# A change to a kernel

A Trainium2 kernel in Tile. Each change is traced through the code before it is run; then its result is given, and at the end why.

## The inputs

From the reference program:

~~~python
D_MODEL = 1024
BATCH = 1
SEQ = 256
DEPTH = 2
GRID_W = 64
CTX_LEN = 256
N_BRANCH = 3
MLA_HEADS = 8
MLA_Q_RANK = 384
MLA_KV_RANK = 256
MLA_NOPE = 64
MLA_ROPE = 32
MLA_V = 64
DIFF_HEADS = 4
DIFF_QK = 64
DIFF_V = 128
RET_HEADS = 4
RET_K = 64
RET_V = 128
RET_CHUNK = 128
BRANCH_W = 512
D_FF = 2816
N_MOD = 9
ROPE_BASE = 10000.0
Q_BLOCK = 128
EPS = 1e-6
PROJ_SIZES = (MLA_Q_RANK, MLA_KV_RANK, MLA_ROPE,
              DIFF_HEADS * 2 * DIFF_QK, DIFF_HEADS * 2 * DIFF_QK, DIFF_HEADS * DIFF_V,
              RET_HEADS * RET_K, RET_HEADS * RET_K, RET_HEADS * RET_V, RET_HEADS * RET_V,
              N_BRANCH * D_MODEL)
PROJ_DIM = sum(PROJ_SIZES)
kernel_name = 'hybrid_mla_diff_retention_trunk'
_drawn_inputs = setup_inputs
def setup_inputs(seed: int = 0) -> dict:
    key = jax.random.key(seed)
    ks = jax.random.split(key, 26)
    f32 = jnp.float32
    d, nl = D_MODEL, DEPTH
    def nrm(i, shape, scale):
        return jax.random.normal(ks[i], shape, f32) * scale
    def gain(i, shape):
        return 1.0 + 0.02 * jax.random.normal(ks[i], shape, f32)
    base_decay = jnp.log(-jnp.log1p(-jnp.exp2(-5.0 - jnp.arange(RET_HEADS, dtype=f32))))
    return {
        'x': nrm(0, (BATCH, SEQ, d), 1.0),
        'c': nrm(1, (BATCH, d), 1.0),
        'ctx': nrm(2, (BATCH, CTX_LEN, d), 1.0),
        'c_ctx': nrm(3, (d,), 1.0),
        'ada_w': nrm(4, (nl, d, N_MOD * d), 0.5 * d ** -0.5),
        'ada_b': nrm(5, (nl, N_MOD * d), 0.02),
        'norm_gain': gain(6, (nl, 3, d)),
        'ffn1_w1': nrm(7, (nl, d, D_FF), d ** -0.5),
        'ffn1_w3': nrm(8, (nl, d, D_FF), d ** -0.5),
        'ffn1_w2': nrm(9, (nl, D_FF, d), D_FF ** -0.5),
        'ffn2_w1': nrm(10, (nl, d, D_FF), d ** -0.5),
        'ffn2_w3': nrm(11, (nl, d, D_FF), d ** -0.5),
        'ffn2_w2': nrm(12, (nl, D_FF, d), D_FF ** -0.5),
        'w_in': nrm(13, (nl, d, PROJ_DIM), d ** -0.5),
        'mla_q_norm': gain(14, (nl, MLA_Q_RANK)),
        'mla_w_qb': nrm(15, (nl, MLA_Q_RANK, MLA_HEADS * (MLA_NOPE + MLA_ROPE)), MLA_Q_RANK ** -0.5),
        'mla_kv_norm': gain(16, (nl, MLA_KV_RANK)),
        'mla_w_kvb': nrm(17, (nl, MLA_KV_RANK, MLA_HEADS * (MLA_NOPE + MLA_V)), MLA_KV_RANK ** -0.5),
        'diff_lambda': nrm(18, (nl, 4, DIFF_QK), 0.1),
        'diff_norm': gain(19, (nl, DIFF_V)),
        'ret_decay': base_decay + 0.05 * jax.random.normal(ks[20], (nl, 2, RET_HEADS), f32),
        'ret_norm': gain(21, (nl, RET_V)),
        'w_branch': nrm(22, (nl, N_BRANCH, BRANCH_W, d), BRANCH_W ** -0.5),
        'w_out': nrm(23, (nl, d, d), d ** -0.5),
        'final_norm': gain(24, (d,)),
    }
def setup_inputs(seed=0):
    import zlib
    import numpy as np
    out = dict(_drawn_inputs(seed))
    spreads = {}
    factors = {'norm_gain': 5.802,
     'mla_q_norm': 8.0,
     'mla_kv_norm': 8.0,
     'diff_norm': 54.358,
     'ret_norm': 8.0,
     'final_norm': 8.084}
    for name, (base, spread) in spreads.items():
        noise = np.random.default_rng([zlib.crc32(name.encode()), seed]).standard_normal(out[name].shape)
        drawn = base * np.exp(spread * noise) if base else spread * noise
        out[name] = jnp.asarray(drawn.astype(out[name].dtype))
    for name, factor in factors.items():
        out[name] = (out[name] * factor).astype(out[name].dtype)
    return out
~~~

## The kernel

This version passes the check below. Parts that the changes do not touch are left out, as marked.

~~~python
import heapq
import math
from collections import deque
from contextlib import ExitStack
import numpy as np
import concourse.bacc as bacc
import concourse.bass as bass
import concourse.tile as tile
from concourse import bass_utils, mybir
F32 = mybir.dt.float32
F32R = mybir.dt.float32r
BF16 = mybir.dt.bfloat16
# ... lines 13 to 16 left out
D = 1024
KD = 8
SEQ = 256
CTX = 256
T = SEQ + CTX
DEPTH = 2
DFF = 2816
NFF = DFF // 128
FF_GROUPS = ((0, 8), (8, 15), (15, 22))
NMOD = 9
EPS = 1e-6
# ... lines 28 to 37 stand in the diff
SM_GAIN = 0
SM_ADAB = 24
SM_QN = SM_ADAB + 72
SM_KVN = SM_QN + 3
SM_DN = SM_KVN + 2
SM_RN = SM_DN + 1
SM_DEC = SM_RN + 1
SM_LAM = SM_DEC + 8
SM_FIN = SM_LAM + 256
SM_W = SM_FIN + 8
FM_DIFF_Q, FM_DIFF_K, FM_RET_Q, FM_RET_K, FM_RET_G, FM_P0, FM_P1, FM_GATE = 0, 4, 8, 10, 12, 16, 19, 21
# ... lines 49 to 53 left out
class Builder:
    TAGS = {"sq": ("a", 2, T), "mod": ("a", 2, T), "silu": ("b", 2, T), "th": ("b", 2, T), "on": ("b", 2, T),
            "gg": ("c", 3, T), "PT": ("c", 3, T), "junk": ("c", 3, T), "P": ("p", 4, T), "acc": ("acc", 2, T), "tail": ("b", 2, T),
            "kctx": ("kc", 1, T), "krope": ("kc", 1, T), "diag": ("diag", 2, 128), "zr": ("d", 2, SEQ),
            "kd": ("d", 2, SEQ), "rt": ("e", 2, SEQ), "state": ("e", 2, SEQ),
            "lamj": ("diag", 2, 128)}
    def __init__(self, ctx, tc, a):
# ... lines 61 to 64 left out
        self.qkv = mk("qkv", 16)
# ... lines 66 to 73 left out
        self.ps_o = mk("ps_o", 1, space=bass.MemoryType.PSUM)
        self.dp = mk("dp", 2, space=bass.MemoryType.DRAM)
        self.clock = {"pe": 0.0, "dve": 0.0, "act": 0.0}
# ... lines 77 to 79 left out
        self.fillq = deque()
        self.adaq = iter(())
        self.owed = 0.0
    def tick(self, ns):
        self.clock["pe"] += ns
        if self.busy:
            return
        while self.events and self.events[0][0] <= self.clock["pe"]:
            self.fire()
    def fire(self):
        t, _, fn = heapq.heappop(self.events)
# ... lines 91 to 94 left out
    def at(self, t, fn):
        heapq.heappush(self.events, (max(t, self.clock["pe"]), self.seq, fn))
        self.seq += 1
    def est(self, eng, ns, after):
        self.clock[eng] = max(self.clock[eng], after) + ns * 1.2 + 60
# ... lines 100 to 115 left out
    def until(self, cond):
        while not cond():
            if not self.advance():
                raise RuntimeError("nothing left to do")
# ... lines 120 to 125 left out
    def drain(self, fills=False):
        while self.events or (fills and self.fillq):
            self.advance()
# ... lines 129 to 132 left out
    def pair(self, name, dt=F32R, pool=None):
        return (pool or self.qkv).tile([128, 2, T], dt, tag="pair", name=name)
    def mm_bank(self):
        return self.ps_mm.tile([128, T], F32, tag="mm", name="mm")
    def s_bank(self):
        return self.ps_s.tile([128, T], F32, tag="s", name="s")
    def t_bank(self):
        return self.ps_t.tile([128, T], F32, tag="t", name="t")
    def o_bank(self):
        return self.ps_o.tile([128, T], F32, tag="o", name="o")
    def tmp(self, name, dt=F32):
        tag, bufs, w = self.TAGS[name]
        return self.tp.tile([128, w * (2 if dt == BF16 else 1)], dt, tag=tag, name=name, bufs=bufs)
    def small(self, w, tag, bufs=3):
        return self.sp.tile([128, w], F32, tag=tag, name=tag, bufs=bufs)
    def unit(self, src, n=1024, big=False, pool=False):
        nc = self.nc
        raw = self.rawp.tile([128, 1024], F32, tag="raw", name="raw")
        nc.sync.dma_start(raw[:, :n], src)
        if big:
            hi, lo = (self.qkv.tile([128, 1024], F32R, tag="pair", name="wx") for _ in range(2))
        else:
            hi, lo = (self.wp.tile([128, 1024], F32R, tag=g, name=g) for g in ("whi", "wlo"))
        nc.scalar.copy(hi[:, :n], raw[:, :n])
        eng = nc.gpsimd if pool else nc.vector
        eng.tensor_tensor(out=lo[:, :n], in0=raw[:, :n], in1=hi[:, :n].bitcast(F32), op=ALU.subtract)
        return hi, lo
    def mm(self, out, lhsT, rhs, start=True, stop=True):
        self.nc.tensor.matmul(out, lhsT=lhsT, rhs=rhs, start=start, stop=stop)
        return max(214.0, out.shape[-1] * 1.67)
# ... lines 163 to 168 left out
    def gemm(self, out, w, acts, cols, m=128, off=0):
# ... lines 170 to 179 left out
    def run(self, g):
        for _ in g:
            pass
    def consts(self):
# ... lines 184 to 186 left out
        self.crow = [self.qkv.tile([128, 1024], F32, tag="pair", name="cond") for _ in range(2)]
        for s in range(2):
            nc.scalar.dma_start(self.crow[s][0:1, :], a["cvec"][s])
        self.ident = cb[:, CB_ID:CB_ID + 128]
        self.ones = cp.tile([128, 128], F32, name="ones")
# ... lines 192 to 195 left out
        self.sm = [cp.tile([128, SM_W], F32, name=f"sm{l}") for l in range(DEPTH)]
# ... lines 197 to 201 left out
        self.xT = []
# ... lines 203 to 213 left out
    def cond(self):
# ... lines 215 to 220 left out
                t = self.qkv.tile([128, 1024], F32, tag="pair", name="cond")
# ... lines 222 to 232 left out
    def ada_dot(self, l, m, k, raw, cond, streams):
        junk = self.tmp("junk", BF16)
        for s in streams:
            self.nc.vector.scalar_tensor_tensor(out=junk, in0=raw, scalar=1.0, in1=cond[s], op0=ALU.mult, op1=ALU.mult,
                                                accum_out=self.mods[l][:, s, m, k:k + 1])
    def ada(self, l, mods, cond):
        nc, a = self.nc, self.a
        M, sm = self.mods[l], self.sm[l]
        self.araw = [self.qkv.tile([128, 1024], F32, tag="pair", name="araw") for _ in range(2)]
# ... lines 242 to 268 left out
    def sumsq(self, acc, chunk, cols, first, tail=None):
        nc = self.nc
        if tail is not None:
            nc.scalar.activation(tail[:, cols], chunk[:, cols], AF.Square)
        elif first:
            nc.scalar.activation(acc[:, cols], chunk[:, cols], AF.Square)
        else:
            sq = self.tmp("sq")
            nc.scalar.activation(sq[:, cols], chunk[:, cols], AF.Square)
            nc.vector.tensor_tensor(out=acc[:, cols], in0=acc[:, cols], in1=sq[:, cols], op=ALU.add)
    def rstd(self, sums, n, scale, tag):
        nc = self.nc
        ms = self.small(4, "ms")
        nc.vector.tensor_scalar(out=ms[:, :n], in0=sums, scalar1=scale, scalar2=EPS, op0=ALU.mult, op1=ALU.add)
        r = self.small(4, tag)
        nc.gpsimd.tensor_tensor(out=r[:, :n], in0=ms[:, :n], in1=self.neghalf[:, :n], op=ALU.pow)
        return r
    def norm_chain(self, acc, nfeat, cols, apply, lag=1300, tail=None):
        nc = self.nc
        n = (cols.stop - cols.start) // 128
        def sums():
            st = self.t_bank()
            c = 0.0
            for b in range(n):
                o = cols.start + b * 128
                c += self.mm(st[:, b:b + 1], acc[:, o:o + 128], self.ones[:, 0:1], True, tail is None)
                if tail is not None:
                    c += self.mm(st[:, b:b + 1], tail[:, o:o + 128], self.ones[:, 0:1], False, True)
            self.tick(c)
            r = self.rstd(st[:, :n], n, 1.0 / nfeat, "rstd")
            dg = []
            for b in range(n):
                d = self.tmp("diag")
                nc.vector.tensor_scalar_mul(d, self.ident, r[:, b:b + 1])
                dg.append(d)
            self.at(self.clock["pe"] + 2000, lambda: bcast(dg))
        def bcast(dg):
            R = self.t_bank()
            c = 0.0
            for b, d in enumerate(dg):
                c += self.mm(R[:, b * 128:(b + 1) * 128], self.ones, d)
            self.tick(c)
            apply(R)
        self.at(self.clock["pe"] + lag, sums)
    def modulate(self, out, chunk, R, gs, sh, cols):
        nc = self.nc
        n = cols.stop - cols.start
        t = self.tmp("mod")
        nc.vector.scalar_tensor_tensor(out=t[:, :n], in0=chunk[:, cols], scalar=gs, in1=R[:, :n],
                                       op0=ALU.mult, op1=ALU.mult)
        hi, lo = out[:, 0, cols], out[:, 1, cols]
        if sh is None:
            nc.scalar.copy(hi, t[:, :n])
            nc.vector.tensor_tensor(out=lo, in0=t[:, :n], in1=hi.bitcast(F32), op=ALU.subtract)
        else:
            self.last_act = nc.scalar.activation(hi, t[:, :n], AF.Identity, bias=sh).ins
            nc.vector.scalar_tensor_tensor(out=lo, in0=t[:, :n], scalar=sh, in1=hi.bitcast(F32),
                                           op0=ALU.add, op1=ALU.subtract)
    def split(self, out, src, cols):
        nc = self.nc
        hi, lo = out[:, 0, cols], out[:, 1, cols]
        nc.scalar.copy(hi, src[:, cols])
        nc.vector.tensor_tensor(out=lo, in0=src[:, cols], in1=hi.bitcast(F32), op=ALU.subtract)
# ... lines 332 to 345 stand in the diff
        tail = self.tmp("tail") if acc is not None else None
        def evac(c, ps, s, hc):
            nc.vector.scalar_tensor_tensor(out=self.xT[c][:, hc], in0=ps[:, hc], scalar=self.mods[l][:, s, gm, c:c + 1],
# ... lines 349 to 354 stand in the diff
        for k, p in enumerate(acts if nfirst else ()):
            kw = slice(k * 128, (k + 1) * 128)
            for (hi, lo), ps in zip(ws, pss):
                self.tick(self.mm3(ps[:, cols], hi[:, kw], lo[:, kw], p[:, 0, cols], p[:, 1, cols], k == 0, k == KD - 1))
        for c in range(KD - ns):
            if c < nfirst:
                ps = pss[c]
            else:
                w = getw(c)
                ps = self.mm_bank()
                self.run(self.gemm(ps, w, acts, cols))
            for s, hc in halves:
                evac(c, ps, s, hc)
            if gm != 5 and after is None:
                self.hook(HOOK[1])
            if c == 2 and pre is not None:
                pre(0)
        if ns:
            last = range(KD - ns, KD)
            ws = [getw(c) for c in last]
            pre(1)
            banks = [self.mm_bank() for _ in last]
            for s, hc in halves:
                for w, ps, c in zip(ws, banks, last):
                    self.run(self.gemm(ps, w, acts, hc))
                    evac(c, ps, s, hc)
                after(s, hc, tail)
        elif after:
            pre(1)
            for s, hc in halves:
                after(s, hc, tail)
    def first_units(self, srcs):
        got = []
        def pre(i):
            if i == 0:
                got.extend(self.unit(x, big=True) for x in srcs[:2])
            else:
                got.extend(self.unit(x) for x in srcs[2:])
        return got, pre
    def ff_evac(self, pa, pb, cols):
        nc = self.nc
        t = self.tmp("silu")
        nc.scalar.activation(t[:, cols], pa[:, cols], AF.Silu)
        gg = self.tmp("gg")
        nc.vector.tensor_tensor(out=gg[:, cols], in0=t[:, cols], in1=pb[:, cols], op=ALU.mult)
        gt = self.pair("g")
        self.split(gt, gg, cols)
# ... lines 402 to 408 stand in the diff
        start = []
# ... lines 410 to 418 stand in the diff
                        c += self.mm3(ps[:, hc], hi[:, ws], lo[:, ws], h[k][:, 0, hc], h[k][:, 1, hc],
                                      k == 0, k == KD - 1)
                    self.tick(c)
            start = [self.ff_evac(banks[2 * f], banks[2 * f + 1], cols) for f in range(2)]
            self.hook(3)
        else:
            start = begun
        h = self.hn
        for gi, (f0, f1) in enumerate(FF_GROUPS):
            gts = start
            start = []
            for f in range(f0 + len(gts), f1):
                wa = self.unit(a["w13"][l, i, f, 0])
                wb = self.unit(a["w13"][l, i, f, 1])
                pa, pb = self.mm_bank(), self.s_bank()
                self.run(self.gemm(pa, wa, h, cols))
                self.run(self.gemm(pb, wb, h, cols))
                gts.append(self.ff_evac(pa, pb, cols))
                self.hook(HOOK[0])
            ng = f1 - f0
# ... lines 439 to 445 stand in the diff
        M, sm = self.mods[0], self.sm[0]
        warm = self.t_bank()
        for _ in range(12):
            self.mm(warm[:, 0:128], self.ones, self.ones)
        nc.scalar.activation(self.ct, self.ct, AF.Silu)
        acc = self.tmp("acc")
        for k in range(KD):
            self.sumsq(acc, self.xT[k], slice(0, T), k == 0)
        cond = self.cond()
        ab1 = self.small(KD, "ab1", 1)
        nc.vector.tensor_scalar_add(ab1, sm[:, SM_ADAB + KD:SM_ADAB + 2 * KD], 1.0)
        st = self.t_bank()
        for b in range(4):
            self.mm(st[:, b:b + 1], acc[:, b * 128:(b + 1) * 128], self.ones[:, 0:1])
        r = self.rstd(st[:, :4], 4, 1.0 / D, "rstd")
        R = self.t_bank()
        dg = self.tmp("on")
        for b in range(4):
            nc.vector.tensor_scalar_mul(dg[:, b * 128:(b + 1) * 128], self.ident, r[:, b:b + 1])
        self.hn = h = [self.pair("h", pool=self.hp) for _ in range(KD)]
        banks = [self.mm_bank(), self.s_bank(), self.mm_bank(), self.s_bank(), self.mm_bank(), self.o_bank()]
        mp = self.t_bank()
        def ada(k):
            raw, raw1 = (self.qkv.tile([128, 1024], F32, tag="pair", name="raw1") for _ in range(2))
# ... lines 470 to 480 stand in the diff
        ws = [ada(0)]
        for b in range(4):
            bs = slice(b * 128, (b + 1) * 128)
            self.mm(R[:, bs], self.ones, dg[:, bs])
        ws.append(ada(1))
        for k in range(KD):
            for s, cols in ((0, HX), (1, HC)):
                self.modulate(h[k], self.xT[k], R[:, cols], self.gs[0][:, s, 0, k:k + 1], M[:, s, 0, k:k + 1], cols)
            w = ws.pop(0)
            for j, ps in enumerate(banks):
                c = slice(j * 128, (j + 1) * 128)
                self.mm3(ps, w[0][:, c], w[1][:, c], h[k][:, 0, :], h[k][:, 1, :], k == 0, k == KD - 1)
            if k + 2 < KD:
                ws.append(ada(k + 2))
        self.adaq = self.ada(0, range(2, NMOD), cond)
        return [self.ff_evac(banks[2 * f], banks[2 * f + 1], slice(0, T)) for f in range(3)]
    def ret_tables(self, l):
        nc = self.nc
        sm = self.sm[l]
        lg = self.sp.tile([128, 8], F32, tag="lg", name="lg", bufs=1)
        nc.scalar.activation(lg, sm[:, SM_DEC:SM_DEC + 8], AF.Exp)
# ... lines 502 to 512 left out
    def ret_masks(self):
        nc, a = self.nc, self.a
        M = [self.pair("mask", F32) for _ in range(2)]
        rf, rb = (self.rawp.tile([128, 1024], F32, tag="raw", name="rel") for _ in range(2))
# ... lines 517 to 527 left out
    def lam(self, l, linit):
# ... lines 529 to 532 left out
        for i in range(2):
            nc.vector.scalar_tensor_tensor(out=j, in0=dl[:, 128 * i:128 * i + 64], scalar=1.0,
                                           in1=dl[:, 128 * i + 64:128 * i + 128], op0=ALU.mult, op1=ALU.mult,
# ... lines 536 to 542 left out
        nc.vector.tensor_scalar_mul(g[:, 0:1], self.sm[l][:, SM_DN:SM_DN + 1], 1.0 - linit)
        nc.vector.tensor_scalar_mul(g[:, 1:2], self.sm[l][:, SM_RN:SM_RN + 1], 0.5)
        self.neglam, self.pgain = n, g
    def rope(self, dst, ps, rows, first, rot, cos, sin, ncols, extra=None):
        nc = self.nc
        r = slice(0, rows)
        f = slice(first, rows)
        z = self.tmp("zr")
        nc.scalar.copy(z[r], ps[r, HX])
        if ncols > SEQ:
            nc.scalar.copy(dst[r, HC], ps[r, HC])
        def turn():
            rp = self.t_bank()
            self.tick(self.mm(rp[r, HX], self.cb[r, rot:rot + rows], z[r]))
            t = self.tmp("rt")
            nc.vector.tensor_tensor(out=t[f], in0=rp[f, HX], in1=self.cb[f, sin:sin + SEQ], op=ALU.mult)
            nc.vector.tensor_tensor(out=z[f], in0=z[f], in1=self.cb[f, cos:cos + SEQ], op=ALU.mult)
            nc.vector.tensor_tensor(out=dst[f, HX], in0=z[f], in1=t[f], op=ALU.add)
            if extra is not None:
                extra()
        self.at(self.clock["pe"] + 1200, turn)
    def fm_proj(self, l, u, h, ncols):
        w = self.unit(self.a["win"][l, u])
        ps = self.mm_bank()
        yield from self.gemm(ps, w, h, slice(0, ncols))
        return ps
    def v_proj(self, l, j, h, halves, first=None):
        nc = self.nc
        out = [self.pair("v", F32) for _ in range(2)]
        banks = [self.mm_bank(), self.mm_bank(), self.s_bank(), self.s_bank()]
# ... lines 573 to 579 stand in the diff
                if first is not None:
                    hi, lo = first[u]
                else:
# ... lines 583 to 588 stand in the diff
                        t = slice(tb * 128, (tb + 1) * 128)
                        c += self.mm3(banks[tb], h[k][:, 0, t], h[k][:, 1, t], hi[:, ws], lo[:, ws], k == 0, k == KD - 1)
                    self.tick(c)
            for tb in tbs:
                if tb % 2:
                    nc.scalar.copy(out[tb // 2][:, tb % 2, :], banks[tb])
                else:
                    nc.vector.tensor_copy(out[tb // 2][:, tb % 2, :], banks[tb])
        return out
    def diff_proj(self, l, h, nq):
        self.dqk = []
        for hd in range(4):
            qk = self.pair("dqk", F32)
            for i, (base, n) in enumerate(((FM_DIFF_Q, nq), (FM_DIFF_K, T))):
                ps = yield from self.fm_proj(l, base + hd, h, n)
                self.rope(qk[:, i, :], ps, 128, 0, CB_RD, CB_DC, CB_DS, n)
            self.dqk.append(qk)
    def ret_proj(self, l, h, nq):
        nc = self.nc
        self.rqk, self.rg = [], []
        self.kctx = self.tmp("kctx")
        def kctx(qk, c):
            def go():
                tk = self.t_bank()
                for b in range(2):
                    nc.tensor.transpose(tk[:, b * 128:(b + 1) * 128], qk[:, 1, SEQ + b * 128:SEQ + (b + 1) * 128],
                                        self.ident)
                self.tick(214)
                kv = self.kctx.rearrange("p (b f) -> p b f", b=2)[:, :, c * 128:(c + 1) * 128]
                nc.vector.tensor_copy(kv, tk[:, 0:256].rearrange("p (b f) -> p b f", b=2))
            return go
        for c in range(2):
            qk = self.pair("rqk", F32)
            for i, (base, n) in enumerate(((FM_RET_Q, nq), (FM_RET_K, T))):
                ps = yield from self.fm_proj(l, base + c, h, n)
                self.rope(qk[:, i, :], ps, 128, 0, CB_RR, CB_RC, CB_RS, n, kctx(qk, c) if i else None)
            self.rqk.append(qk)
# ... lines 626 to 673 left out
    def diff_attn(self, l, nqb, gap):
        nc = self.nc
        scale = 64 ** -0.5
# ... lines 677 to 679 left out
        nq = nqb * 128
# ... lines 681 to 696 left out
        def unit(hd, qb, st):
# ... lines 698 to 744 left out
            def fin(on):
                w = nqb * 128
                yt = self.back(on, nqb)
                yp = self.pair("y")
                hi, lo = yp[:, 0, :w], yp[:, 1, :w]
                nc.scalar.activation(hi, yt[:, :w], AF.Copy, scale=self.pgain[:, 0:1])
                nc.vector.scalar_tensor_tensor(out=lo, in0=yt[:, :w], scalar=self.pgain[:, 0:1], in1=hi.bitcast(F32),
                                               op0=ALU.mult, op1=ALU.subtract)
                y[hd] = yp
# ... lines 754 to 756 left out
        for hd in range(4):
            st = {}
# ... lines 759 to 771 left out
    def ret_attn(self, l, nqb, gap):
# ... lines 773 to 776 left out
        def unit(hd):
# ... lines 778 to 801 left out
            def inner():
# ... lines 803 to 819 left out
                self.tick(cst)
                self.at(self.est("act", 600, self.clock["pe"]), lambda: cross(on))
            def cross(on):
                sq = self.t_bank()
                cst = 0.0
                for qb in range(2):
                    cst += self.mm(sq[:, qb * 256:(qb + 1) * 256], qk[r, 0, qb * 128:(qb + 1) * 128], state[r, :])
                self.tick(cst)
                for qb in range(2):
                    for d in range(2):
                        qs = slice(qb * 128, (qb + 1) * 128)
                        nc.vector.scalar_tensor_tensor(out=on[:, qs],
                                                       in0=sq[:, qb * 256 + d * 128:qb * 256 + (d + 1) * 128],
                                                       scalar=self.dec[:, 2 * d, hd, qb:qb + 1], in1=on[:, qs],
                                                       op0=ALU.mult, op1=ALU.add)
                ss = self.small(4, "ss4")
                oj = self.tmp("sq")
                for q in range(nqb):
                    qs = slice(q * 128, (q + 1) * 128)
                    nc.scalar.activation(oj[:, qs], on[:, qs], AF.Square, accum_out=ss[:, q:q + 1])
                t = self.est("act", 250 * nqb, self.est("dve", 900, self.clock["pe"]))
                self.row_norm(on, ss, nqb)
                self.at(self.est("dve", 900, t + 1300), lambda: fin(on))
            def fin(on):
                yt = self.back(on, nqb)
                yf = self.tmp("gg")
                nc.vector.scalar_tensor_tensor(out=yf[:, :w], in0=yt[:, :w], scalar=self.pgain[:, 1:2],
                                               in1=self.rg[c][:, hd % 2, :w], op0=ALU.mult, op1=ALU.mult)
                yp = self.pair("y")
                self.split(yp, yf, slice(0, w))
                y[hd] = yp
                left[0] -= 1
            self.at(ta, inner)
        for hd in range(4):
            self.until(lambda: left[0] < 2)
            left[0] += 1
            unit(hd)
            self.tick(0)
# ... lines 858 to 885 stand in the diff
        self.rope(kr, ps, 96, 64, CB_RM, CB_MC, CB_MS, T)
    def mla_v(self, l):
        nc = self.nc
        hi, lo = self.unit(self.a["wkvv"][l])
        p1 = self.pn[0]
        self.mv = [self.pair("mv", F32) for _ in range(2)]
        for tb in range(4):
            ps = self.mm_bank()
            t = slice(tb * 128, (tb + 1) * 128)
            c = 0.0
            for k in range(2):
                ws = slice(k * BW, (k + 1) * BW)
                c += self.mm3(ps, p1[k][:, 0, t], p1[k][:, 1, t], hi[:, ws], lo[:, ws], k == 0, k == 1)
            self.tick(c)
            if tb % 2:
                nc.scalar.copy(self.mv[tb // 2][:, tb % 2, :], ps)
            else:
                nc.vector.tensor_copy(self.mv[tb // 2][:, tb % 2, :], ps)
    def mla_rope(self, l, nq):
        self.qrope = self.pair("qrope", F32)
        for c in range(2):
            w = self.unit(self.a["wqr"][l, c], 384)
            ps = self.mm_bank()
            yield from self.gemm(ps, w, self.pn[1], slice(0, nq))
            self.rope(self.qrope[:, c, :], ps, 128, 0, CB_RM, CB_MC, CB_MS, nq)
    def mla_heads(self, l, nq, pr):
        nc, a = self.nc, self.a
        w = self.unit(a["wqk"][l, pr], 640)
        qk = [self.pair("mqk", F32) for _ in range(2)]
        for j, (act, off, n) in enumerate(((self.pn[0], 384, T), (self.pn[1], 0, nq))):
            ps = self.mm_bank()
            yield from self.gemm(ps, w, act, slice(0, n), off=off)
# ... lines 918 to 927 left out
        def done():
            self.mqk[pr] = qk
        self.at(self.clock["pe"] + 2500, done)
    def mla_attn(self, l, h, nq, nqb, gap):
        nc = self.nc
        scale = 96 ** -0.5
# ... lines 934 to 936 left out
        def unit(pr, qb, st):
# ... lines 938 to 984 left out
        for pr in range(4):
            nxt = self.mla_heads(l, nq, pr + 1) if pr < 3 else iter(())
            st = {}
# ... lines 988 to 1012 left out
    def merge(self, l, br, y, h, nq, first):
# ... lines 1014 to 1016 left out
        if first:
            self.acc = [None] * KD
        if last:
            self.hacc = []
        for c in range(KD):
            if last:
                th = self.th[c // 2][:, c % 2, :]
            else:
                th = self.tmp("th")
                yield from self.gate(l, br * KD + c, h, nq, th[:, cols])
            if c % 2 == 0:
                wy = self.unit(a["wbr"][l, br, c // 2])
            py = self.mm_bank()
            yield from self.gemm(py, wy, y, cols, off=(c % 2) * 512)
            if first:
                self.acc[c] = self.xp.tile([128, T], F32, tag="x", name="acc")
                nc.vector.scalar_tensor_tensor(out=self.acc[c][:, cols], in0=th[:, cols], scalar=1.0, in1=py[:, cols],
                                               op0=ALU.add, op1=ALU.mult)
            else:
                t = self.tmp("gg")
                nc.vector.scalar_tensor_tensor(out=t[:, cols], in0=th[:, cols], scalar=1.0, in1=py[:, cols],
                                               op0=ALU.add, op1=ALU.mult)
                nc.vector.tensor_tensor(out=self.acc[c][:, cols], in0=self.acc[c][:, cols], in1=t[:, cols], op=ALU.add)
            if last:
                hp = self.pair("hacc", pool=self.hp)
                self.split(hp, self.acc[c], cols)
                self.hacc.append(hp)
    def mixer(self, l, nq, first, spill, acc, after, pre):
        nc, a = self.nc, self.a
        nqb = nq // 128
        halves = ((0, HX), (1, HC))
        self.dv = self.v_proj(l, 0, None, halves, first)
        h = self.hn
        for k in range(KD):
            nc.gpsimd.dma_start(spill[k][:, 0:nq], self.xT[k][:, 0:nq])
        with self.tc.issue_after(self.last_act):
            self.lam(l, 0.8 - 0.6 * math.exp(-0.3 * l))
        self.run(self.diff_proj(l, h, nq))
        self.rv = self.v_proj(l, 1, h, ((None, slice(0, T)),))
# ... lines 1056 to 1069 stand in the diff
        self.run(self.mla_rope(l, nq))
        self.mqk = {}
        self.run(self.mla_heads(l, nq, 0))
        self.drain(True)
        self.th = []
        ymla = self.mla_attn(l, h, nq, nqb, GAP_MLA)
        self.drain(True)
        self.run(self.merge(l, 0, ymla, None, nq, False))
        self.xT = []
        for k in range(KD):
            t = self.xp.tile([128, T], F32, tag="x", name="x")
            nc.gpsimd.dma_start(t[:, 0:nq], spill[k][:, 0:nq])
# ... lines 1082 to 1087 stand in the diff
        self.consts()
        self.load_x()
        begun = self.startup()
        self.late_consts()
        spills = [self.dp.tile([KD, 128, T], F32, name=f"spill{l}", tag=f"spill{l}", bufs=1) for l in range(DEPTH)]
        first = None
        for l in range(DEPTH):
            last = l == DEPTH - 1
            halves = both[:1] if last else both
            acc = self.tmp("acc")
            nxt, pre = self.first_units([a["wv"][l, 0, u] for u in range(4)])
            self.ffn(l, 0, both, first, acc, lambda *v: self.start_norm(l, 1, acc, *v), pre, begun)
            begun = None
            self.run(self.adaq)
            acc2 = self.tmp("acc")
            first, pre = self.first_units(self.ff_units(l, 1))
            self.mixer(l, SEQ if last else T, nxt, spills[l], acc2,
                       lambda *v: self.start_norm(l, 2, acc2, *v), pre)
            if not last:
                self.adaq = self.ada(l + 1, range(NMOD), self.cond())
# ... lines 1108 to 1127 stand in the diff
def _consts():
    f = np.float32
    cb = np.zeros((128, CB_W), f)
    cb[:, CB_ID:CB_ID + 128] = np.eye(128, dtype=f)
    def rot(base, rows, dim, first=0):
        h = dim // 2
        for s in range(first, rows, dim):
            for i in range(h):
                cb[s + i + h, base + s + i] = -1.0
                cb[s + i, base + s + i + h] = 1.0
# ... lines 1138 to 1140 left out
    t = np.arange(SEQ)
    row, col = (t // GRID_W).astype(f), (t % GRID_W).astype(f)
    def table(d, pos):
        inv = (f(ROPE_BASE) ** (-np.arange(0, d, 2, dtype=f) / f(d))).astype(f)
        ang = (pos.astype(f)[:, None] * inv[None, :]).astype(f)
        c, s = np.cos(ang).T, np.sin(ang).T
        return np.concatenate([c, c]), np.concatenate([s, s])
    for j in range(4):
        c, s = table(32, row if j % 2 == 0 else col)
        cb[32 * j:32 * j + 32, CB_DC:CB_DC + SEQ] = c
        cb[32 * j:32 * j + 32, CB_DS:CB_DS + SEQ] = s
    for j in range(2):
        c, s = table(64, t)
        cb[64 * j:64 * j + 64, CB_RC:CB_RC + SEQ] = c
        cb[64 * j:64 * j + 64, CB_RS:CB_RS + SEQ] = s
    for j in range(8):
        c, s = table(16, row if j % 2 == 0 else col)
        cb[16 * j:16 * j + 16, CB_MC:CB_MC + SEQ] = c
        cb[16 * j:16 * j + 16, CB_MS:CB_MS + SEQ] = s
    pos = np.arange(SEQ, dtype=f).reshape(2, 128).T
    cb[:, CB_POS:CB_POS + 2] = pos + 1
    cb[:, CB_POS + 2:CB_POS + 4] = SEQ - 1 - pos
    cb[:, CB_POS + 4:CB_POS + 6] = SEQ - pos
# ... lines 1164 to 1180 left out
def _layout(i):
# ... lines 1182 to 1201 left out
    z = np.zeros((L, D, 64), w.dtype)
    g["wkr"] = _cols(np.concatenate([z, p[2]], 2), 96)[:, 0]
    v = np.stack([p[5], p[8]], 1)
    g["wv"] = np.ascontiguousarray(v.reshape(L, 2, 4, 2, 128, 512).transpose(0, 1, 2, 4, 3, 5)).reshape(L, 2, 4, 128, 1024)
    kvb = i["mla_w_kvb"].reshape(L, 256, 8, 128)
    kn = np.ascontiguousarray(kvb[..., :64]).reshape(L, 256, 512)
    kv = np.ascontiguousarray(kvb[..., 64:]).reshape(L, 2, 128, 512)
    kn = _cols(kn, 128)
    g["wkvv"] = np.ascontiguousarray(kv.transpose(0, 2, 1, 3)).reshape(L, 128, 1024)
    qb = i["mla_w_qb"].reshape(L, 384, 8, 96)
    qn = _cols(np.ascontiguousarray(qb[..., :64]).reshape(L, 384, 512), 128)
    g["wqr"] = _cols(np.ascontiguousarray(qb[..., 64:]).reshape(L, 384, 256), 128)
    g["wqk"] = np.concatenate([qn, kn], 3)
    wb = _cols(i["w_branch"], 128)
    wb = wb[:, [0, 1, 2]].reshape(L, 3, 4, 2, 128, 512).transpose(0, 1, 2, 4, 3, 5)
    g["wbr"] = np.ascontiguousarray(wb).reshape(L, 3, 4, 128, 1024)
    g["wout"] = _cols(i["w_out"], 128)
    sm = []
    for l in range(L):
        rep = lambda v: np.repeat(np.asarray(v).reshape(1, -1), 128, 0)
        sm.append(np.concatenate([
# ... lines 1223 to 1225 left out
            rep(i["ret_decay"][l]), rep(i["diff_lambda"][l]), _fm(i["final_norm"])], 1))
    g["smalls"] = np.ascontiguousarray(np.stack(sm))
    g["consts"], g["rel"] = _consts()
    return g
def kernel(**inputs):
    inputs = {k: np.asarray(v) for k, v in inputs.items()}
    g = _layout(inputs)
    nc = bacc.Bacc("TRN2", target_bir_lowering=False, num_devices=1)
    a, arrays = {}, {}
    for n, v in g.items():
# ... lines 1236 to 1247 stand in the diff
~~~

## The check

Each version is built for the chip and then run in the instruction-level simulator with its race detector on. The run must end, and the outputs must be finite and agree with the reference within bounds. A version can fail by a data race, a semaphore race, a deadlock, NaN or inf, wrong values, a read of memory that it has not written, or a refusal by the build. The simulator fills memory that was never written with NaN and refuses most reads of bytes that still belong to an earlier tile. Tile gives a tile its slot at its first write; tiles of one tag take their slots in the order in which the code first writes them, while other ready work may be reordered; a deadlock over slots is found when the kernel is built.

## Change 1, to the kernel above

~~~diff
--- before.py
+++ after.py
@@ -28,10 +28,11 @@
 GRID_W = 64
 ROPE_BASE = 10000.0
 BW = 512
-GAP_DIFF = 600
+GAP_DIFF = (700, 1500)
 GAP_RET = 4000
 GAP_MLA = 2600
-LAG = (1500, 6500)
+LAG = (1500, 3000)
+STEP = 700
 HOOK = (2.2, 0.9)
 HX = slice(0, SEQ)
 HC = slice(SEQ, T)
@@ -332,14 +333,17 @@
     def start_norm(self, l, j, acc, s, cols, tail):
         if s == 0:
             self.hn = [self.pair("h", pool=self.hp) for _ in range(KD)]
-            self.hready = set()
+            self.hready = [0, 0]
         def apply(R):
-            for k in range(KD):
+            def one(k):
                 self.modulate(self.hn[k], self.xT[k], R, self.gs[l][:, s, j, k:k + 1],
                               self.mods[l][:, s, 3 * j, k:k + 1], cols)
-            self.hready.add(s)
+                self.hready[s] = k + 1
+                if k + 1 < KD:
+                    self.at(self.clock["pe"] + STEP, lambda: one(k + 1))
+            one(0)
         self.norm_chain(acc, D, cols, apply, LAG[s], tail)
-    def out_phase(self, getw, acts, l, gm, halves, acc, after, pre):
+    def out_phase(self, getw, acts, l, gm, halves, acc, after, pre, each=None):
         nc = self.nc
         cols = slice(halves[0][1].start, halves[-1][1].stop)
         ns = 3 if len(halves) == 2 and after else 0
@@ -349,6 +353,8 @@
                                            in1=self.xT[c][:, hc], op0=ALU.mult, op1=ALU.add)
             if acc is not None:
                 self.sumsq(acc, self.xT[c], hc, c == 0, tail if c == KD - 1 else None)
+            if each is not None:
+                each(c)
         nfirst = 2 if gm == 5 else 0
         ws = [getw(c) for c in range(nfirst)]
         pss = [self.mm_bank() for _ in ws]
@@ -402,7 +408,7 @@
         return gt
     def ff_units(self, l, i):
         return [self.a["w13"][l, i, f, j] for f in range(2) for j in range(2)]
-    def ffn(self, l, i, halves, first, acc, after, pre, begun=None):
+    def ffn(self, l, i, halves, first, acc, after, pre, begun=None, each=None):
         nc, a = self.nc, self.a
         cols = slice(halves[0][1].start, halves[-1][1].stop)
         gm = 2 if i == 0 else 8
@@ -410,9 +416,9 @@
         if begun is None:
             banks = [self.mm_bank(), self.s_bank(), self.mm_bank(), self.s_bank()]
             for s, hc in halves:
-                self.until(lambda: s in self.hready)
                 h = self.hn
                 for k in range(KD):
+                    self.until(lambda: self.hready[s] > k)
                     c = 0.0
                     for (hi, lo), ps in zip(first, banks):
                         ws = slice(k * 128, (k + 1) * 128)
@@ -439,7 +445,7 @@
             w2 = a["w2a"][l, i] if gi == 0 else a["w2b"][l, i, gi - 1]
             end = gi == len(FF_GROUPS) - 1
             self.out_phase(lambda c: self.unit(w2[c], ng * 128), gts, l, gm, halves,
-                           acc if end else None, after if end else None, pre if end else None)
+                           acc if end else None, after if end else None, pre if end else None, each if end else None)
     def startup(self):
         nc, a = self.nc, self.a
         l = 0
@@ -470,11 +476,11 @@
             nc.sync.dma_start(raw, a["ada0"][k])
             nc.sync.dma_start(raw1, a["ada"][0, 1, k])
             w = self.unit(a["wst"][k], 768, pool=True)
+            self.ada_dot(0, 1, k, raw1, cond, (0, 1))
             for j in range(KD):
                 self.mm(mp[:, 2 * k:2 * k + 2], raw[:, j * 128:(j + 1) * 128], self.ct[:, j, :], j == 0, j == KD - 1)
             nc.vector.tensor_scalar(out=M[:, :, 0, k], in0=mp[:, 2 * k:2 * k + 2],
                                     scalar1=sm[:, SM_ADAB + k:SM_ADAB + k + 1], scalar2=None, op0=ALU.add)
-            self.ada_dot(0, 1, k, raw1, cond, (0, 1))
             nc.vector.tensor_scalar(out=self.gs[0][:, :, 0, k], in0=M[:, :, 1, k], scalar1=ab1[:, k:k + 1],
                                     scalar2=sm[:, SM_GAIN + k:SM_GAIN + k + 1], op0=ALU.add, op1=ALU.mult)
             return w
@@ -573,7 +579,6 @@
         units = first
         for s, hc in halves:
             if first is not None:
-                self.until(lambda: s in self.hready)
                 h = self.hn
             tbs = range(hc.start // 128, hc.stop // 128)
             for u in range(4):
@@ -583,6 +588,8 @@
                     hi, lo = self.unit(self.a["wv"][l, j, u])
                 for i in range(2):
                     k = 2 * u + i
+                    if first is not None:
+                        self.until(lambda: self.hready[s] > k)
                     ws = slice(i * BW, (i + 1) * BW)
                     c = 0.0
                     for tb in tbs:
@@ -858,28 +865,29 @@
             self.gap(gap)
         self.until(lambda: all(v is not None for v in y))
         return y
-    def mla_proj(self, l, h, nq):
-        nc, a = self.nc, self.a
-        sm = self.sm[l]
-        self.pn = [None, None]
-        for j, (base, n, nch, gcol) in enumerate(((FM_P1, T, 2, SM_KVN), (FM_P0, nq, 3, SM_QN))):
-            acc = self.tmp("acc")
-            raws = []
-            for i in range(nch):
-                ps = yield from self.fm_proj(l, base + i, h, n)
-                if i % 2 == 0:
-                    zt = self.pair("z", F32)
-                z = zt[:, i % 2, :]
-                nc.scalar.copy(z[:, :n], ps[:, :n])
-                self.sumsq(acc, z, slice(0, n), i == 0)
-                raws.append(z)
-            def apply(R, j=j, raws=raws, n=n, gcol=gcol):
-                pn = [self.pair("pn") for _ in raws]
-                for i, z in enumerate(raws):
-                    self.modulate(pn[i], z, R, sm[:, gcol + i:gcol + i + 1], None, slice(0, n))
-                self.pn[j] = pn
-            self.norm_chain(acc, 128 * nch, slice(0, n), apply, 2500)
-        w = self.unit(a["wkr"][l], 768)
+    def mla_norm(self, l, h, j, base, n, nch, gcol):
+        nc, sm = self.nc, self.sm[l]
+        acc = self.tmp("acc")
+        raws = []
+        for i in range(nch):
+            ps = yield from self.fm_proj(l, base + i, h, n)
+            if i % 2 == 0:
+                zt = self.pair("z", F32)
+            z = zt[:, i % 2, :]
+            nc.scalar.copy(z[:, :n], ps[:, :n])
+            self.sumsq(acc, z, slice(0, n), i == 0)
+            raws.append(z)
+        def apply(R):
+            pn = [self.pair("pn") for _ in raws]
+            for i, z in enumerate(raws):
+                self.modulate(pn[i], z, R, sm[:, gcol + i:gcol + i + 1], None, slice(0, n))
+            self.pn[j] = pn
+        self.norm_chain(acc, 128 * nch, slice(0, n), apply, 2500)
+    def mla_p1(self, l, h, nq):
+        yield from self.mla_norm(l, h, 0, FM_P1, T, 2, SM_KVN)
+    def mla_p0(self, l, h, nq):
+        yield from self.mla_norm(l, h, 1, FM_P0, nq, 3, SM_QN)
+        w = self.unit(self.a["wkr"][l], 768)
         ps = self.mm_bank()
         yield from self.gemm(ps[0:96, :], w, h, slice(0, T), m=96)
         self.krope = kr = self.tmp("krope")
@@ -1056,14 +1064,16 @@
         self.drain()
         with self.tc.issue_after(self.last_act):
             self.ret_tables(l)
+        self.pn = [None, None]
         self.fillq.append(self.ret_proj(l, h, nq))
-        ydiff = self.diff_attn(l, nqb, GAP_DIFF)
+        self.fillq.append(self.mla_p1(l, h, nq))
+        ydiff = self.diff_attn(l, nqb, GAP_DIFF[l])
         self.drain(True)
         self.fillq.append(self.merge(l, 1, ydiff, h, nq, True))
         self.gap(3000)
         yret = self.ret_attn(l, nqb, GAP_RET)
         self.fillq.append(self.merge(l, 2, yret, h, nq, False))
-        self.run(self.mla_proj(l, h, nq))
+        self.run(self.mla_p0(l, h, nq))
         self.until(lambda: self.pn[1] is not None)
         self.until(lambda: len(self.fillq) <= 1)
         self.mla_v(l)
@@ -1082,6 +1092,33 @@
             self.xT.append(t)
         self.out_phase(lambda c: self.unit(a["wout"][l, c]), self.hacc, l, 5, halves if nq == T else halves[:1],
                        acc, after, pre)
+    def turn_out(self, c):
+        nc = self.nc
+        if c % 4 == 0:
+            self.ot = [self.t_bank() if b else self.o_bank() for b in range(2)]
+            self.outs = getattr(self, "outs", []) + [self.ot]
+        xg = self.tmp("zr")
+        nc.vector.tensor_scalar_mul(xg, self.xT[c][:, HX], self.sm[0][:, SM_FIN + c:SM_FIN + c + 1])
+        def go(ot=self.ot):
+            for b in range(2):
+                nc.tensor.transpose(ot[b][:, (c % 4) * 128:(c % 4 + 1) * 128], xg[:, b * 128:(b + 1) * 128], self.ident)
+            self.tick(236)
+        self.at(self.clock["pe"] + 1200, go)
+    def finish(self, acc, tail):
+        nc = self.nc
+        self.drain()
+        st = self.s_bank()
+        for b in range(2):
+            ts = slice(b * 128, (b + 1) * 128)
+            self.mm(st[:, b:b + 1], acc[:, ts], self.ones[:, 0:1], True, False)
+            self.mm(st[:, b:b + 1], tail[:, ts], self.ones[:, 0:1], False, True)
+        r = self.rstd(st[:, :2], 2, 1.0 / D, "rstd")
+        for b in range(2):
+            o = self.qkv.tile([128, D], F32, tag="pair", name="fin")
+            nc.scalar.activation(o[:, 0:512], self.outs[0][b], AF.Copy, scale=r[:, b:b + 1])
+            nc.sync.dma_start(self.a["out"][b, :, 0:512], o[:, 0:512])
+            nc.vector.tensor_scalar_mul(o[:, 512:1024], self.outs[1][b], r[:, b:b + 1])
+            nc.sync.dma_start(self.a["out"][b, :, 512:1024], o[:, 512:1024])
     def build(self):
         nc, a = self.nc, self.a
         both = ((0, HX), (1, HC))
@@ -1108,20 +1145,8 @@
             acc = self.tmp("acc")
             nxt, pre = (None, None) if last else self.first_units(self.ff_units(l + 1, 0))
             if last:
-                done = []
-                def fin(R):
-                    for k in range(KD):
-                        if k % 2 == 0:
-                            o2 = self.qkv.tile([128, 2, SEQ], F32, tag="pair", name="fin")
-                        o = o2[:, k % 2, :]
-                        nc.vector.scalar_tensor_tensor(out=o, in0=self.xT[k][:, HX],
-                                                       scalar=self.sm[0][:, SM_FIN + k:SM_FIN + k + 1],
-                                                       in1=R[:, HX], op0=ALU.mult, op1=ALU.mult)
-                        if k % 2:
-                            nc.sync.dma_start(a["out"][:, k - 1:k + 1, :], o2)
-                self.ffn(l, 1, halves, first, acc, lambda s, hc, tail: self.norm_chain(acc, D, HX, fin, 1300, tail),
-                         lambda i: None)
-                self.drain()
+                self.ffn(l, 1, halves, first, acc, lambda s, hc, tail: self.finish(acc, tail), lambda i: None,
+                         each=self.turn_out)
             else:
                 self.ffn(l, 1, halves, first, acc, lambda *v: self.start_norm(l + 1, 0, acc, *v), pre)
                 first = nxt
@@ -1236,12 +1261,11 @@
         v = np.ascontiguousarray(v)
         arrays[f"in_{n}"] = v
         a[n] = nc.dram_tensor(f"in_{n}", v.shape, mybir.dt.from_np(v.dtype), kind="ExternalInput").ap()
-    a["out"] = nc.dram_tensor("out_0", (128, KD, SEQ), F32, kind="ExternalOutput").ap()
+    a["out"] = nc.dram_tensor("out_0", (2, 128, D), F32, kind="ExternalOutput").ap()
     with tile.TileContext(nc) as tc:
         with ExitStack() as ctx:
             b = Builder(ctx, tc, a)
             with tc.manual_schedule(engines={ET.PE}):
                 b.build()
     r = bass_utils.run_bass_kernel_spmd(nc, [arrays], core_ids=[0])
-    out = r.results[0]["out_0"].transpose(1, 0, 2).reshape(D, SEQ)
-    return np.ascontiguousarray(out.T).reshape(1, SEQ, D)
+    return np.ascontiguousarray(r.results[0]["out_0"]).reshape(1, SEQ, D)
~~~

### Trace

1. The hunks in order.
 - Constants: `GAP_DIFF` becomes a pair, `LAG` shrinks to (1500, 3000), and `STEP = 700` is new.
 - `start_norm`: `hready` becomes two counters. The eight `modulate` calls become chained events that read the R bank (tag "t").
 - `out_phase` and `ffn`: a new `each` callback after each evacuated chunk, and waits per k.
 - `startup`: `ada_dot` moves ahead of the `mp` matmuls.
 - `v_proj`: waits per k.
 - `mla_proj` splits into `mla_p1` (queued as fill during `diff_attn`) and `mla_p0`. Tags "acc" and "pair" are touched.
 - `turn_out` and `finish` are new. They touch PSUM tags "o", "t", "s" and, in SBUF, tags "d" (the tile named "zr") and "pair", besides the small tiles of `rstd`.
 - `build` and `kernel`: the last norm is replaced, and the output becomes (2, 128, 1024).

2. `GAP_DIFF[l]` is indexed with l = 0 and 1, and both entries exist. It reaches `self.gap(gap)` as a number, as before. Closed.

3. `start_norm`: does `one` capture the right k? It is a function with parameter k, so `lambda: one(k + 1)` holds its own k. At k=0, `hready[s] = 1` and the next event is pushed. At k=7, `hready[s] = 8` and nothing follows. The waits `self.hready[s] > k` are evaluated inside `until` on the spot, and k=7 needs 8, which is reached. For the last layer's second FFN only s=0 is in `halves`, so `hready[1]` staying 0 is never tested there. The waits close.

4. R is now read over seven later events. Can another "t" tile on PE starve? R's remaining readers are the `modulate` calls on VectorE. Their inputs are `xT`, `gs` and R itself, all produced by work already issued. As far as these inputs go, a PE instruction waiting for R's slot waits on VectorE work that does not wait on that PE instruction. No cycle shows in the printed lines.

5. `startup`: `ada_dot(0, 1, k, raw1, cond, (0, 1))` needs `raw1`, whose DMA is issued two lines above, and `cond`. It writes `mods[0][:, s, 1, k]`, which `gs` reads later in the same call. The matmuls into `mp` do not touch it. Closed.

6. `mla_p1` and `mla_p0`: `self.pn = [None, None]` is now set before the fill is queued, so index 0 exists when `apply` stores to it. `self.drain(True)` after `diff_attn` finishes the fills and events before `mla_p0` runs. Afterwards `until(lambda: self.pn[1] is not None)` precedes `mla_v`, which uses `pn[0]`. Names close. In slots, one "z" and two "pn" tiles now live in `qkv` ("pair", 16) together with `dv`, `rv`, `dqk`, `rqk` and `y`. The counts depend on left-out lines of `diff_attn` and `ret_proj`, so the pressure is noted and not decided.

7. `out_phase` in the last FFN: `halves` has one entry, so `ns` is 0. `gm` is 8, so `nfirst` is 0. The loop covers c = 0..7, and each trip runs a gemm, then `evac`, then `each(c)`, which is `turn_out(c)`. After the loop, `after(0, HX, tail)` calls `finish`. `each` is passed only for the end group, so `xT[c]` is final when read.

8. `turn_out`, first trip, c=0: `self.ot = [self.t_bank() if b else self.o_bank() for b in range(2)]` makes one "o" tile (O0) and one "t" tile (T0). `xg` is the [128, 256] tile "zr". At the event, two transposes write columns 0:128 of O0 and T0. An fp32 transpose into PSUM from SBUF operands is legal. Trips c=1, 2, 3 fill columns 128:512 of the same tiles. Each 128-column transpose is its own complete write, and 512 fp32 is one 2 KiB bank. Addressing closes.

9. Trip c=4: `c % 4 == 0` makes O1 and T1 and appends them to `self.outs`. How many "o" slots exist? The pool line is `self.ps_o = mk("ps_o", 1, space=bass.MemoryType.PSUM)`, and `o_bank` passes no `bufs`. The same helper appears as `mk("qkv", 16)` and `mk("dp", 2, ...)`, so the number reads as the buffer count. The helper's body is left out, so a cross-check helps. PSUM has 8 banks per partition, as the Trainium skill's PSUM page states. `startup` holds accumulators for all k in three "mm", two "s" and one "o" banks, while `R` and `mp`, two "t" tiles, stay live across the same loop. That already is 3 + 2 + 1 + 2 = 8. A second "o" bank does not fit whatever the helper does.

10. So who releases O0? Its only reader is `nc.scalar.activation(o[:, 0:512], self.outs[0][b], ...)` with b=0 in `finish`. That activation takes `scale=r[:, b:b + 1]`. `r` comes from `rstd(st[:, :2], ...)`, which reads `st`, written by the four `self.mm(st[:, b:b + 1], ...)` calls in `finish`.

11. Where do those matmuls stand against the first write of O1? `finish` starts with `self.drain()`, which fires every pending event, so the transposes of c = 4..7 are all emitted before the `st` matmuls. The PE order is the code's order under `tc.manual_schedule(engines={ET.PE})`, and the Trainium skill's tensor page has matmuls starting and completing in program order. The first transpose of c=4 into O1 needs the single "o" slot. That slot is freed only after the ScalarE read of O0, which needs `r`, which needs the `st` matmuls behind that transpose on PE. The cycle is closed: O1's transpose, O0's release, the activation, `r`, `st`, and PE order back to O1's transpose.

12. Could timing break the cycle? Events fire earlier or later within the loop, but never after `finish`'s drain, and no reader of O0 is printed before `finish`. The "t" tiles T0 and T1 fit two slots, with `st` placed in "s", which agrees with that tag being sized for two. Only "o" is short.

13. Remaining parts. The "zr" tile of c is read by its transposes about 1200 ns after its scaling, and each gemm between takes far longer, so two slots suffice. The `finish` outputs cover `a["out"][b, :, 0:512]` and `512:1024` for both b, matching (2, 128, 1024) and the final reshape. `SM_FIN + c` indexes the eight final gains per feature, and the row scale `r` is per token on the transposed side. The arithmetic is right but is not reached.

14. Weighing: the cycle over the one "o" slot exists on every schedule and follows from printed lines. The possible "pair" shortage of step 6 would end the same way. Forecast: the build finds a slot deadlock when O1 asks for the bank that O0 still holds.

Verdict before the run: it deadlocks (chance of passing: 3 in 100).

### Result

The version deadlocked.

~~~text
DeadlockException: Deadlock detected!
Tile o_19643 (needed by I-19666, InstMatmult from kernel.py::1104) is waiting for a slot of tag 'o' (without tag= or offset=, a tile's tag is its name) of pool 'ps_o' (bufs=1); all of that tag's slots are held by o_19497.
If the tiles on a line above must be live at the same time, raise bufs= for their tag or give some of them another tag.
  line 1265, in kernel: with tile.TileContext(nc) as tc:
~~~

## Trying a fix

Steps 9 to 11 found it: the message's o_19497 is O0 in the one-slot pool ps_o, and I-19666 is the transpose first writing O1 (the tile o_19643). The second group needs another bank; tag "s" has one to spare beside `st`.

~~~diff
--- before.py
+++ after.py
@@ -1096,5 +1096,5 @@
         nc = self.nc
         if c % 4 == 0:
-            self.ot = [self.t_bank() if b else self.o_bank() for b in range(2)]
+            self.ot = [self.s_bank() if c else self.o_bank(), self.t_bank()]
             self.outs = getattr(self, "outs", []) + [self.ot]
         xg = self.tmp("zr")
~~~

The four output banks become one "o", one "s" and two "t", and `st` takes the second "s": five banks, beside three for "mm", make eight. The last `out_phase` takes only "mm" for its products, and the earlier "s" tiles are released by `ff_evac`. No printed line asks for a third "t" or "s" there. Left-out lines, wrong values or a race that the build fault hid remain the risk, which looks small. Chance of passing: 88 in 100.

The patched version passed the check.

The pass confirms that the "o" bank alone blocked the build and that the values agree; nothing was run on a chip. The patch cures the fault and adds no order: the second group's first tile moves to tag "s", and the change keeps all it set out to do. It gives up one "s" bank until `finish`. That tag "s" has two slots was read from `startup`, since its pool line is left out; the run bears it out.

## Why change 1 failed

A tile keeps its slot until its last use, read or write, and while all slots of the tag are held, a later tile of the tag cannot be written; the rule comes from Tile. It turns into a cycle when that use depends on work behind the waiting write on an engine whose order is fixed, as `tc.manual_schedule` fixes that of PE here. Before the change no such wait existed: the last norm scaled `xT` straight into SBUF tiles in `fin`, so no output stayed in PSUM across the loop.

On a chip. The build stops while the instructions are being ordered, so no program exists and nothing reaches a chip.

The trace in hindsight. Steps 9 to 11 decided it, and they hold. Step 9 read the slot count from a helper whose body is left out and cross-checked it by 3 + 2 + 1 + 2 = 8 banks; that sum took the "mm", "s" and "t" counts from how many tiles `startup` holds live, and the message confirms only the one for "o". Step 6 left the "pair" pressure open on left-out lines; the patched version does not change those lines, and it builds, so they cause no such deadlock. The pass also supports steps 4 and 13, on R's chain and the output layout.

To carry over. When a tile, in PSUM or in SBUF, is kept across a loop and its last reader depends on later work of an engine whose order is fixed (here by `tc.manual_schedule`) and that also writes the tag's next tiles, count the tiles of each tag live at that point against the tag's bufs, including the tile that the later work needs.
